# A change to a kernel

A Trainium2 kernel in Tile for eight cores. Each change is traced through the code before it is run; then its result is given, and at the end why.

## The inputs

From the reference program:

~~~python
D_MODEL = 2048
BATCH = 1
SEQ = 256
DEPTH = 1
CHUNK = 64
N_HEADS_M = 4
HEAD_DIM_M = 256
D_M = N_HEADS_M * HEAD_DIM_M
N_HEADS_SB = 8
HEAD_DIM_SB = 128
D_SB = N_HEADS_SB * HEAD_DIM_SB
CONV_W = 4
D_FF = 5632
D_PLE = 256
Q_BLOCK = 128
ALPHA = (2.0 * DEPTH) ** 0.25
BETA = (8.0 * DEPTH) ** -0.25
LN_EPS = 1e-5
NEG_BIG = -1e30
F_BIAS_LO = 3.0
F_BIAS_HI = 6.0
IN_COLS = 4 * D_M + 2 * N_HEADS_M + 3 * D_SB + 2 * D_MODEL
kernel_name = "hybrid_mlstm_stickbreaking_macaron_deepnorm"
_drawn_inputs = setup_float32
def setup_float32(seed: int = 0) -> dict:
    key = jax.random.key(0)
    ks = jax.random.split(key, 24)
    f32 = jnp.float32
    def nrm(k, shape, scale):
        return jax.random.normal(k, shape, f32) * scale
    col_scale = jnp.concatenate([
        jnp.ones((2 * D_M,), f32), jnp.full((D_M,), BETA, f32),
        jnp.ones((D_M + 2 * N_HEADS_M + 2 * D_SB,), f32), jnp.full((D_SB,), BETA, f32),
        jnp.ones((2 * D_MODEL,), f32)])
    f_bias = jnp.linspace(F_BIAS_LO, F_BIAS_HI, N_HEADS_M, dtype=f32)
    b_gates_m = jnp.concatenate([nrm(ks[5], (DEPTH, N_HEADS_M), 0.1),
                                 f_bias[None, :] + nrm(ks[6], (DEPTH, N_HEADS_M), 0.1)], axis=-1)
    return {
        "x": nrm(ks[0], (BATCH, SEQ, D_MODEL), 1.0),
        "p": nrm(ks[1], (DEPTH, BATCH, SEQ, D_PLE), 1.0),
        "ffn1_w1": nrm(ks[2], (DEPTH, D_MODEL, D_FF), D_MODEL ** -0.5),
        "ffn1_w3": nrm(ks[3], (DEPTH, D_MODEL, D_FF), D_MODEL ** -0.5),
        "ffn1_w2": nrm(ks[4], (DEPTH, D_FF, D_MODEL), BETA * D_FF ** -0.5),
        "ln1_g": 1.0 + nrm(ks[7], (DEPTH, D_MODEL), 0.02),
        "ln1_b": nrm(ks[8], (DEPTH, D_MODEL), 0.02),
        "w_in": nrm(ks[9], (DEPTH, D_MODEL, IN_COLS), D_MODEL ** -0.5) * col_scale,
        "b_gates_m": b_gates_m,
        "conv_m": nrm(ks[10], (DEPTH, CONV_W, 2 * D_M), CONV_W ** -0.5),
        "norm_m": 1.0 + nrm(ks[11], (DEPTH, D_M), 0.02),
        "w_up_m": nrm(ks[12], (DEPTH, D_M, D_MODEL), BETA * D_M ** -0.5),
        "w_up_sb": nrm(ks[13], (DEPTH, D_SB, D_MODEL), BETA * D_SB ** -0.5),
        "w_out": nrm(ks[14], (DEPTH, D_MODEL, D_MODEL), BETA * D_MODEL ** -0.5),
        "ln2_g": 1.0 + nrm(ks[15], (DEPTH, D_MODEL), 0.02),
        "ln2_b": nrm(ks[16], (DEPTH, D_MODEL), 0.02),
        "ffn2_w1": nrm(ks[17], (DEPTH, D_MODEL, D_FF), D_MODEL ** -0.5),
        "ffn2_w3": nrm(ks[18], (DEPTH, D_MODEL, D_FF), D_MODEL ** -0.5),
        "ffn2_w2": nrm(ks[19], (DEPTH, D_FF, D_MODEL), BETA * D_FF ** -0.5),
        "ln3_g": 1.0 + nrm(ks[20], (DEPTH, D_MODEL), 0.02),
        "ln3_b": nrm(ks[21], (DEPTH, D_MODEL), 0.02),
        "w_ple_gate": nrm(ks[22], (DEPTH, D_MODEL, D_MODEL), D_MODEL ** -0.5),
        "w_ple_proj": nrm(ks[23], (DEPTH, D_PLE, D_MODEL), D_PLE ** -0.5),
    }
def setup_float32(seed=0):
    import zlib
    import numpy as np
    out = dict(_drawn_inputs(seed))
    spreads = {}
    factors = {'ln1_g': 3.088,
     'ln1_b': 2.885,
     'norm_m': 8.0,
     'ln2_g': 3.022,
     'ln2_b': 3.196,
     'ln3_g': 3.201,
     'ln3_b': 3.073}
    for name, (base, spread) in spreads.items():
        noise = np.random.default_rng([zlib.crc32(name.encode()), seed]).standard_normal(out[name].shape)
        drawn = base * np.exp(spread * noise) if base else spread * noise
        out[name] = jnp.asarray(drawn.astype(out[name].dtype))
    for name, factor in factors.items():
        out[name] = (out[name] * factor).astype(out[name].dtype)
    return out
def setup_inputs():
    return {k: jnp.asarray(v).astype(jnp.bfloat16) for k, v in setup_float32(0).items()}
~~~

## The kernel

This version passes the check below.

~~~python
from concourse import mybir
import concourse.bass as bass
from concourse.masks import make_identity
BF = mybir.dt.bfloat16
F32 = mybir.dt.float32
ACT = mybir.ActivationFunctionType
ALU = mybir.AluOpType
AX = mybir.AxisListType
ALPHA = 2.0 ** 0.25
EPS = 1e-5
ALL = ("core_a", "core_b", "hbm")
GROUPS = [list(range(8))]
def input_shard_spec():
    col = (None, None, ALL)
    row = (None, ALL, None)
    return {
        "ffn1_w1": col, "ffn1_w3": col, "ffn1_w2": row,
        "ffn2_w1": col, "ffn2_w3": col, "ffn2_w2": row,
        "w_up_m": col, "w_up_sb": col, "w_out": row,
        "w_ple_gate": col, "w_ple_proj": col,
    }
def kernel(tc, ins, outs):
    from contextlib import ExitStack
    with ExitStack() as es:
        _body(tc, ins, outs, es)
class Sched:
    def __init__(self):
        self.t = 0.0
        self.ev = {}
    def fire(self, name, dt=0.0):
        self.ev[name] = self.t + dt
    def run(self, tasks):
        st = [[g, ("at", 0.0)] for g in tasks]
        while st:
            best = None
            for s in st:
                kind, v = s[1]
                r = v if kind == "at" else max([self.ev.get(n, 1e9) for n in v])
                if r <= self.t + 1e-9:
                    best = s
                    break
                if best is None or r < best[2]:
                    best = [s[0], s[1], r, s]
            if len(best) == 4:
                assert best[2] < 1e8, "stuck"
                self.t = best[2]
                best = best[3]
            try:
                kind, v = next(best[0])
            except StopIteration:
                st.remove(best)
                continue
            if kind == "pe":
                self.t += v
                best[1] = ("at", self.t)
            elif kind == "wait":
                best[1] = ("at", self.t + v)
            else:
                best[1] = ("ev", v if isinstance(v, tuple) else (v,))
def _body(tc, ins, outs, es):
    nc = tc.nc
    pid = nc.partition_id()
    ds = bass.ds
    V, S, G, T = nc.vector, nc.scalar, nc.gpsimd, nc.tensor
    ET = mybir.EngineType
    sch = Sched()
    cp = es.enter_context(tc.sbuf_pool(name="const", bufs=1))
    wp = es.enter_context(tc.sbuf_pool(name="wts", bufs=1))
    ap_ = es.enter_context(tc.sbuf_pool(name="act", bufs=1))
    xp = es.enter_context(tc.sbuf_pool(name="xch", bufs=1))
    tp = es.enter_context(tc.sbuf_pool(name="tmp", bufs=2))
    pp = es.enter_context(tc.psum_pool(name="ps", bufs=8))
    big = [xp.tile([128, 8, 512], BF, name=f"big{h}") for h in range(2)]
    ydb = [xp.tile([128, 8, 256], BF, name=f"ydb{h}") for h in range(2)]
    xgb = [xp.tile([128, 8, 256], BF, name=f"xgb{h}") for h in range(2)]
    cc = es.enter_context(tc.collective(replica_groups=GROUPS, sems=18,
                                        shared_outs=[t[:] for t in big + ydb + xgb]))
    es.enter_context(tc.manual_schedule(engines={ET.PE, ET.Activation, ET.DVE, ET.Pool}))
    semi = [0]
    def exchange(dst, src, **pat):
        sem = cc.sems[semi[0]]
        semi[0] += 1
        inc = cc.remote_dma_broadcast_einops(dst, src, remote_sem=sem, **pat)
        cc.wait_inc(sem, inc, acquire=[dst])
    def a2a(dst, src):
        exchange(dst, src, rearrange="R p S f -> S p R f")
    def ag(dst, src):
        exchange(dst, src, repeat="R p f -> S p R f")
    def psum():
        return pp.tile([128, 512], F32, tag="ps", name="ps")
    def psb():
        return pp.tile([128, 1024], BF, tag="ps", name="psb")
    def ft(shape=(128, 256)):
        return tp.tile(list(shape), F32, tag="f", name="ft", bufs=8)
    def bt_(shape=(128, 256)):
        return tp.tile(list(shape), BF, tag="b", name="bt", bufs=6)
    def cpy(eng, out, in_):
        if eng is S:
            S.copy(out, in_)
        else:
            eng.tensor_copy(out, in_)
    S.preload_act_table_set("natural_log_exp_and_others")
    inflight = []
    WINDOW = 3.4
    def dma(out, in_, us, limit=True):
        i = nc.sync.dma_start(out=out, in_=in_)
        tot = us
        for j, (p, d) in enumerate(reversed(inflight)):
            tot += d
            if tot > WINDOW and j >= 1:
                tc.add_manual_dep(i.ins, p.ins.name, mybir.DependencyInfo(
                    mybir.DependencyClass.Sync, mybir.DependencyReason.DATA), reason="bounded queue")
                break
        inflight.append((i, us))
        return i
    x = ins["x"][0]
    xr = x.rearrange("(h p) d -> p h d", p=128)
    xin = wp.tile([128, 2, 2048], BF, tag="wu", name="xin")
    class FFN:
        pass
    def alloc_ffn(n):
        f = FFN()
        f.a = wp.tile([128, 16, 704], BF, tag="w1", name="w1t")
        f.b = wp.tile([128, 16, 704], BF, tag="w3", name="w3t")
        f.c = wp.tile([128, 6, 2048], BF, tag="w2", name="w2t")
        f.tl = wp.tile([128, 16, 128], BF, tag="wtl", name="wtl")
        f.w1 = ins[f"ffn{n}_w1"][0].rearrange("(k p) f -> p k f", p=128)
        f.w3 = ins[f"ffn{n}_w3"][0].rearrange("(k p) f -> p k f", p=128)
        f.w2 = ins[f"ffn{n}_w2"][0]
        return f
    def load_g1(f, k):
        dma(f.a[:, k:k + 2, 0:384], f.w1[:, k:k + 2, 0:384], 0.6)
        dma(f.b[:, k:k + 2, 0:384], f.w3[:, k:k + 2, 0:384], 0.6)
    def load_g2(f):
        for k in range(0, 16, 4):
            dma(f.a[:, k:k + 4, 384:704], f.w1[:, k:k + 4, 384:704], 1.0)
            dma(f.b[:, k:k + 4, 384:704], f.w3[:, k:k + 4, 384:704], 1.0)
    def tail_copy(f):
        G.tensor_copy(f.tl[:, :, 0:64], f.a[:, :, 640:704])
        G.tensor_copy(f.tl[:, :, 64:128], f.b[:, :, 640:704])
    def load_w2(f):
        w2v = f.w2[0:640].rearrange("(k p) d -> p k d", p=128)
        for q in range(4):
            cs = slice(512 * q, 512 * q + 512)
            dma(f.c[0:64, 5, cs], f.w2[640:704, cs], 0.2)
            dma(f.c[:, 0:3, cs], w2v[:, 0:3, cs], 1.2)
            dma(f.c[:, 3:5, cs], w2v[:, 3:5, cs], 0.8)
    f1 = alloc_ffn(1)
    for c in range(8):
        dma(xin[:, :, 256 * c:256 * c + 256], xr[:, :, 256 * c:256 * c + 256], 0.4)
        load_g1(f1, 2 * c)
    load_g2(f1)
    load_w2(f1)
    ident = cp.tile([128, 128], BF, name="ident")
    make_identity(nc, ident[:])
    identh = cp.tile([128, 128], BF, name="identh")
    V.tensor_scalar_mul(identh[:], ident[:], 0.5)
    def const(shape, val, name, dt=F32):
        t = cp.tile(shape, dt, name=name)
        V.memset(t[:], val)
        return t
    def tri(src, name, dt, fill, base, cf, cm):
        t = cp.tile([128, 128], dt, name=name)
        G.affine_select(out=t[:], in_=src[:], compare_op=ALU.is_ge, fill=fill, base=base,
                        pattern=[[cf, 128]], channel_multiplier=cm)
        return t
    ones_n = const([128, 128], 1.0 / 2048.0, "ones_n")
    epsc = const([128, 1], EPS, "epsc")
    ones_b = const([128, 128], 1.0, "ones_b", BF)
    ones_h = const([128, 128], 1.0 / 256.0, "ones_h", BF)
    negones = const([128, 128], -1.0, "negones")
    one_r = const([1, 128], 1.0, "one_r")
    zeros = const([128, 128], 0.0, "zeros")
    zb = const([128, 128], 0.0, "zb", BF)
    onef = const([128, 128], 1.0, "onef")
    ntri = tri(negones, "ntri", F32, 0.0, 0, -1, 1)
    bigm = tri(zeros, "bigm", F32, 1e30, 0, 1, -1)
    negm = tri(zb, "negm", BF, -1e30, -1, 1, -1)
    strict = tri(onef, "strict", F32, 0.0, -1, 1, -1)
    par, hd = pid % 2, pid // 2
    base = par * 1024 + hd * 256
    prow = cp.tile([128, 128], BF, name="prow")
    V.memset(prow[:], 0.0)
    pin = ap_.tile([128, 2, 256], BF, name="pin")
    bg = cp.tile([1, 8], BF, name="bg")
    def load_params():
        q = S
        for i, nm in enumerate(("ln1_g", "ln1_b", "ln2_g", "ln2_b", "ln3_g", "ln3_b")):
            q.dma_start(out=prow[16 * i:16 * i + 16, :], in_=ins[nm][0].rearrange("(m p) -> m p", p=128))
        q.dma_start(out=prow[96:97, :], in_=ins["norm_m"][0:1, ds(pid * 128, 128)])
        for c in range(2):
            q.dma_start(out=prow[97 + 4 * c:101 + 4 * c, :], in_=ins["conv_m"][0][:, ds(base + 128 * c, 128)])
        q.dma_start(out=bg[:], in_=ins["b_gates_m"][0:1, :])
        q.dma_start(out=pin[:], in_=ins["p"][0, 0].rearrange("(h p) d -> p h d", p=128))
    load_params()
    bgd = cp.tile([1, 2], F32, name="bgd")
    pcol = cp.tile([128, 128], F32, name="pcol")
    lng = [pcol[:, 32 * i:32 * i + 16] for i in range(3)]
    lnb = [pcol[:, 32 * i + 16:32 * i + 32] for i in range(3)]
    normg = pcol[:, 96:97]
    diag = cp.tile([128, 8, 128], BF, name="diag")
    pT = ap_.tile([128, 2, 256], BF, name="pT")
    xT = wp.tile([128, 16, 256], BF, tag="wo", name="xT")
    hT = ap_.tile([128, 6, 256], BF, name="hT")
    res = [ap_.tile([128, 16, 16], F32, name=f"res{h}") for h in range(2)]
    def setup_params():
        pst = psb()
        T.transpose(pst[:, 0:128], prow[:], ident[:])
        V.tensor_copy(pcol[:], pst[:, 0:128])
        V.tensor_copy(bgd[:, 0:1], bg[:, ds(hd, 1)])
        V.tensor_copy(bgd[:, 1:2], bg[:, ds(hd + 4, 1)])
        for i in range(8):
            G.tensor_scalar_mul(diag[:, i, :], ident[:], pcol[:, 97 + i:98 + i])
        pst = psb()
        for h in range(2):
            for kk in range(2):
                T.transpose(pst[:, kk * 256 + h * 128:kk * 256 + h * 128 + 128],
                            pin[:, h, kk * 128:kk * 128 + 128], ident[:])
        V.tensor_copy(pT[:].rearrange("p k t -> p (k t)"), pst[:, 0:512])
        for h in range(2):
            V.tensor_scalar_mul(res[h][:], xT[:, :, ds(pid * 16 + 128 * h, 16)], ALPHA)
    evac_i = [0]
    def evac(out, in_):
        evac_i[0] ^= 1
        cpy(S if evac_i[0] else V, out, in_)
    srcs = [None, None]
    def y_partial(h, q, passes):
        if q == 0:
            srcs[h] = xp.tile([128, 8, 256], BF, tag=f"src{h}", name=f"src{h}")
        sv = srcs[h][:].rearrange("p s (m t) -> p m s t", t=16)
        ps = psum()
        for mm in range(4):
            pl = passes(4 * q + mm)
            for i, (l, r) in enumerate(pl):
                T.matmul(ps[:, mm * 128:mm * 128 + 128], lhsT=l, rhs=r, start=(i == 0), stop=(i == len(pl) - 1))
        for hf in range(2):
            evac(sv[:, 4 * q + 2 * hf:4 * q + 2 * hf + 2],
                 ps[:, 256 * hf:256 * hf + 256].rearrange("p (m s t) -> p m s t", m=2, s=8))
    XCH = 3.2
    def chain(h, idn, li, ev_in, ev_out):
        yield "ev", ev_in
        dst = big[h][:, :, 0:256]
        a2a(dst, srcs[h][:])
        yield "wait", XCH
        ps = psum()
        for r in range(8):
            T.matmul(ps[:, 0:256], lhsT=idn[:], rhs=dst[:, r, :], start=(r == 0), stop=(r == 7))
        z = ft()
        V.tensor_tensor(z[:], ps[:, 0:256], res[h][:].rearrange("p m t -> p (m t)"), ALU.add)
        sq = ft()
        S.activation(sq[:], z[:], ACT.Square)
        st = tp.tile([128, 32], F32, tag="st", name="st")
        V.reduce_sum(st[:, 0:16], z[:].rearrange("p (m t) -> p t m", t=16), axis=AX.X)
        V.reduce_sum(st[:, 16:32], sq[:].rearrange("p (m t) -> p t m", t=16), axis=AX.X)
        yield "pe", 1.05
        yield "wait", 1.7
        ps2 = psum()
        T.matmul(ps2[:, 0:32], lhsT=ones_n[:], rhs=st[:], start=True, stop=True)
        mv = tp.tile([128, 32], F32, tag="mv", name="mv")
        V.tensor_copy(mv[:], ps2[:, 0:32])
        var = tp.tile([128, 16], F32, tag="var", name="var")
        V.tensor_tensor(var[:], mv[:, 0:16], mv[:, 0:16], ALU.mult)
        V.tensor_tensor(var[:], mv[:, 16:32], var[:], ALU.subtract)
        S.activation(var[:], var[:], ACT.Ln, bias=epsc[:])
        S.activation(var[:], var[:], ACT.Exp, scale=-0.5)
        z3 = z[:].rearrange("p (m t) -> p m t", t=16)
        bt = lambda a: a.unsqueeze(1).broadcast_to([128, 16, 16])
        bm = lambda a: a.unsqueeze(2).broadcast_to([128, 16, 16])
        V.tensor_tensor(z3, z3, bt(mv[:, 0:16]), ALU.subtract)
        V.tensor_tensor(z3, z3, bt(var[:]), ALU.mult)
        V.tensor_tensor(z3, z3, bm(lng[li]), ALU.mult)
        xo = bt_()
        V.tensor_tensor(xo[:].rearrange("p (m t) -> p m t", t=16), z3, bm(lnb[li]), ALU.add)
        ag(xgb[h][:], xo[:])
        if li < 2:
            V.tensor_tensor(res[h][:], z3, bm(lnb[li]), ALU.add)
            V.tensor_scalar_mul(res[h][:], res[h][:], ALPHA)
        yield "pe", 0.3
        sch.fire(ev_out, 2.6 + XCH)
    xgv = [xgb[h][:].rearrange("p r (k t) -> p r k t", t=16) for h in range(2)]
    def sigmoid(e, in_):
        V.tensor_scalar(e, in_, -1.0, 80.0, ALU.mult, ALU.min)
        S.activation(e, e, ACT.Exp)
        S.activation(e, e, ACT.Ln, bias=1.0)
        S.activation(e, e, ACT.Exp, scale=-1.0)
    def silu_mul(out, p1, p3, np_, n):
        e = ft()[0:np_, 0:n]
        sigmoid(e, p1)
        V.tensor_tensor(e, p1, e, ALU.mult)
        V.tensor_tensor(out, e, p3, ALU.mult)
    def up_tile(f, rhs, t0, j):
        ps = psum()
        if j < 5:
            for i, w in enumerate((f.a, f.b)):
                for k in range(16):
                    T.matmul(ps[:, 128 * i:128 * i + 128], lhsT=w[:, k, 128 * j:128 * j + 128], rhs=rhs(k),
                             start=(k == 0), stop=(k == 15))
            silu_mul(hT[:, j, t0:t0 + 128], ps[:, 0:128], ps[:, 128:256], 128, 128)
            return 2.15
        for k in range(16):
            T.matmul(ps[:, 0:128], lhsT=f.tl[:, k, :], rhs=rhs(k), start=(k == 0), stop=(k == 15))
        silu_mul(hT[0:64, 5, t0:t0 + 128], ps[0:64, 0:128], ps[64:128, 0:128], 64, 128)
        return 1.1
    def w2_passes(f, t0):
        def passes(m):
            r = [(f.c[:, k, 128 * m:128 * m + 128], hT[:, k, t0:t0 + 128]) for k in range(5)]
            r.append((f.c[0:64, 5, 128 * m:128 * m + 128], hT[0:64, 5, t0:t0 + 128]))
            return r
        return passes
    def ffn1():
        a, b = f1.a, f1.b
        pss = [psum() for _ in range(6)]
        def xpose(c):
            pst = psb()
            for kk in range(2):
                for h in range(2):
                    T.transpose(pst[:, kk * 256 + h * 128:kk * 256 + h * 128 + 128],
                                xin[:, h, (2 * c + kk) * 128:(2 * c + kk) * 128 + 128], ident[:])
            o = xT[:, 2 * c:2 * c + 2, :].rearrange("p k t -> p (k t)")
            cpy(V, o[:, 0:256], pst[:, 0:256])
            cpy(S, o[:, 256:512], pst[:, 256:512])
        xpose(0)
        for c in range(8):
            if c < 7:
                xpose(c + 1)
            for k in (2 * c, 2 * c + 1):
                for j in range(3):
                    for i, w in enumerate((a, b)):
                        T.matmul(pss[2 * j + i][:, 0:256], lhsT=w[:, k, 128 * j:128 * j + 128], rhs=xT[:, k, :],
                                 start=(k == 0), stop=(k == 15))
            yield "pe", 2.0
        for j in range(3):
            silu_mul(hT[:, j, :], pss[2 * j][:, 0:256], pss[2 * j + 1][:, 0:256], 128, 256)
        pss = [psum() for _ in range(4)]
        for k in range(16):
            for j in range(3, 5):
                for i, w in enumerate((a, b)):
                    T.matmul(pss[2 * (j - 3) + i][:, 0:128], lhsT=w[:, k, 128 * j:128 * j + 128], rhs=xT[:, k, 0:128],
                             start=(k == 0), stop=(k == 15))
        for j in range(3, 5):
            silu_mul(hT[:, j, 0:128], pss[2 * (j - 3)][:, 0:128], pss[2 * (j - 3) + 1][:, 0:128], 128, 128)
        tail_copy(f1)
        yield "pe", 4.3
        setup_params()
        yield "pe", up_tile(f1, lambda k: xT[:, k, 128:256], 128, 3)
        yield "pe", up_tile(f1, lambda k: xT[:, k, 0:128], 0, 5)
        pA, pB = w2_passes(f1, 0), w2_passes(f1, 128)
        rb = lambda k: xT[:, k, 128:256]
        for q in range(4):
            y_partial(0, q, pA)
            yield "pe", 1.65
            if q == 1:
                yield "pe", up_tile(f1, rb, 128, 4)
        sch.fire("y1A", 0.4)
        yield "pe", up_tile(f1, rb, 128, 5)
        for q in range(4):
            y_partial(1, q, pB)
            yield "pe", 1.65
        sch.fire("y1B", 0.4)
        sch.fire("ffn1_done")
    w_in = ins["w_in"][0].rearrange("(k p) f -> p k f", p=128)
    wif8 = wp.tile([128, 16, 8], BF, name="wif8")
    wif = wp.tile([128, 16, 33], BF, name="wif")
    ws = wp.tile([128, 2, 16, 256], BF, tag="ws", name="ws")
    wsb = wp.tile([128, 3, 16, 128], BF, name="wsb")
    dma(wif8[:], w_in[:, :, 4096:4104], 0.9)
    for i in range(2):
        for k in range(0, 16, 4):
            dma(ws[:, i, k:k + 4], w_in[:, k:k + 4, ds(base + 2048 * i, 256)], 0.8)
    for i, off in enumerate((4104, 5128, 6152)):
        for k in range(0, 16, 4):
            dma(wsb[:, i, k:k + 4], w_in[:, k:k + 4, ds(pid * 128 + off, 128)], 0.73)
    W = FFN()
    def loads2():
        yield "ev", "ffn1_done"
        W.wg = wp.tile([128, 2, 16, 256], BF, tag="w2", name="wg")
        for i, off in enumerate((7176, 9224)):
            for k in range(0, 16, 4):
                dma(W.wg[:, i, k:k + 4], w_in[:, k:k + 4, ds(pid * 256 + off, 256)], 0.8)
        W.wu = wp.tile([128, 2, 8, 256], BF, tag="wu", name="wu")
        for i, nm in enumerate(("w_up_m", "w_up_sb")):
            wv = ins[nm][0].rearrange("(k p) c -> p k c", p=128)
            for k in range(0, 8, 4):
                dma(W.wu[:, i, k:k + 4], wv[:, k:k + 4], 0.8)
        W.wo = wp.tile([128, 2, 2048], BF, tag="wo", name="wo")
        wov = ins["w_out"][0].rearrange("(k p) c -> p k c", p=128)
        for k in range(2):
            for q in range(2):
                dma(W.wo[:, k, 1024 * q:1024 * q + 1024], wov[:, k, 1024 * q:1024 * q + 1024], 0.8)
        sch.fire("mixw")
        yield "ev", "gates_done"
        W.f2 = alloc_ffn(2)
        for k in range(0, 16, 2):
            load_g1(W.f2, k)
        load_g2(W.f2)
        load_w2(W.f2)
        W.wpg = wp.tile([128, 16, 256], BF, tag="ws", name="wpg")
        wpgv = ins["w_ple_gate"][0].rearrange("(k p) c -> p k c", p=128)
        for k in range(0, 16, 4):
            dma(W.wpg[:, k:k + 4], wpgv[:, k:k + 4], 0.8)
        W.wpp = wp.tile([128, 2, 256], BF, name="wpp")
        dma(W.wpp[:], ins["w_ple_proj"][0].rearrange("(k p) c -> p k c", p=128), 0.4)
        sch.fire("f2w")
    pre = ap_.tile([128, 2, 260], BF, name="pre")
    carry = ap_.tile([1, 2], F32, name="carry")
    ucol = ap_.tile([128, 2], F32, name="ucol")
    qk = [ap_.tile([128, 2, 2, 128], BF, name=f"qk{h}") for h in range(2)]
    vfull = ap_.tile([128, 2, 2, 128], BF, name="vfull")
    svt = ap_.tile([128, 2, 128], BF, name="svt")
    skT = ap_.tile([128, 256], BF, name="skT")
    sqT = [ap_.tile([128, 128], BF, name=f"sqT{h}") for h in range(2)]
    og = ap_.tile([128, 2, 128], F32, name="og")
    sg = [ap_.tile([128, 2, 256], F32, name=f"sg{h}") for h in range(2)]
    mbs = [ap_.tile([128, 256], F32, tag="mb", name=f"mb{h}") for h in range(1)]
    ysrc = [xp.tile([128, 2, 128], BF, name=f"ys{h}") for h in range(2)]
    def setup_mixer():
        V.memset(wif[:], 0.0)
        V.tensor_copy(wif[:, :, 0:1], wif8[:, :, ds(hd, 1)])
        V.tensor_copy(wif[:, :, 32:33], wif8[:, :, ds(hd + 4, 1)])
        V.memset(pre[:, :, 0:4], 0.0)
    def proj(h, w, ps):
        for k in range(16):
            T.matmul(ps, lhsT=w(k), rhs=xgv[h][:, :, k, :], start=(k == 0), stop=(k == 15))
    def gates_if(h, ps):
        g4 = tp.tile([1, 8, 128], F32, tag="g4", name="g4", bufs=1)
        r = lambda i: g4[:, i, :]
        V.tensor_scalar_add(r(0), ps[0:1, 0:128], bgd[:, 0:1])
        V.tensor_scalar_add(r(1), ps[32:33, 0:128], bgd[:, 1:2])
        S.activation(r(2), r(1), ACT.Abs)
        S.activation(r(2), r(2), ACT.Exp, scale=-1.0)
        S.activation(r(2), r(2), ACT.Ln, bias=1.0)
        V.scalar_tensor_tensor(r(3), r(1), 0.0, r(2), ALU.min, ALU.subtract)
        V.tensor_tensor_scan(r(4), r(3), zeros[0:1, :], 0.0 if h == 0 else carry[:, 0:1], ALU.add, ALU.add)
        V.tensor_tensor(r(5), r(0), r(4), ALU.subtract)
        V.tensor_tensor_scan(r(6), r(5), r(5), -3.0e38 if h == 0 else carry[:, 1:2], ALU.max, ALU.max)
        V.tensor_tensor(r(7), r(4), r(6), ALU.add)
        if h == 0:
            V.tensor_copy(carry[:, 0:1], g4[:, 4, 127:128])
            V.tensor_copy(carry[:, 1:2], g4[:, 6, 127:128])
        return g4
    def gates_bcast(h, g4):
        ps2 = psum()
        T.matmul(ps2[:, 0:256], lhsT=one_r[:], rhs=g4[:, 6:8, :], start=True, stop=True)
        T.matmul(ps2[:, 256:257], lhsT=g4[:, 5, :], rhs=one_r[:, 0:1], start=True, stop=True)
        V.tensor_copy(ucol[:, h:h + 1], ps2[:, 256:257])
        mb = ap_.tile([128, 256], F32, tag="mb", name="mb")
        V.tensor_copy(mb[:, 0:128], ps2[:, 0:128])
        V.tensor_scalar(mb[:, 128:256], ps2[:, 128:256], -1.0, 80.0, ALU.mult, ALU.min)
        return mb
    def front(h):
        yield "ev", f"x1{'AB'[h]}"
        if h == 0:
            setup_mixer()
        t0 = 128 * h
        src = xp.tile([128, 4, 128], BF, tag=f"qs{h}", name=f"qs{h}")
        ps = psum()
        for i in range(2):
            proj(h, lambda k: ws[:, 0, k, 128 * i:128 * i + 128], ps[:, 128 * i:128 * i + 128])
        V.tensor_copy(pre[:, :, 4 + t0:4 + t0 + 128], ps[:, 0:256].rearrange("p (i t) -> p i t", i=2))
        yield "pe", 2.15
        ps = psum()
        for i in range(2):
            proj(h, lambda k: ws[:, 1, k, 128 * i:128 * i + 128], ps[:, 128 * i:128 * i + 128])
        S.copy(src[:, 2:4, :].rearrange("p a b -> p (a b)"), ps[:, 0:256])
        ps2 = psum()
        for i in range(2):
            for j in range(4):
                T.matmul(ps2[:, 128 * i:128 * i + 128], lhsT=diag[:, 4 * i + j, :],
                         rhs=pre[:, i, t0 + 1 + j:t0 + 1 + j + 128], start=(j == 0), stop=(j == 3))
        e = ft()
        sigmoid(e[:], ps2[:, 0:256])
        V.tensor_tensor(src[:, 0:2, :].rearrange("p a b -> p (a b)"), ps2[:, 0:256], e[:], ALU.mult)
        ag(big[h][:], src[:].rearrange("p a b -> p (a b)"))
        yield "pe", 2.7
        sch.fire(f"qk{h}", 1.2 + XCH + 0.7)
        ps = psum()
        proj(h, lambda k: wif[:, k, :], ps[0:33, 0:128])
        g4 = gates_if(h, ps)
        W.g4 = g4
        yield "pe", 1.1
        sch.fire(f"g4{h}", 3.0)
        ps = psum()
        for i in range(2):
            proj(h, lambda k: wsb[:, i, k, :], ps[:, 128 * i:128 * i + 128])
        S.mul(sqT[h][:], ps[:, 0:128], 128.0 ** -0.5)
        V.tensor_copy(skT[:, t0:t0 + 128], ps[:, 128:256])
        yield "pe", 2.15
        sch.fire(f"sqk{h}", 0.4)
        ps = psum()
        proj(h, lambda k: wsb[:, 2, k, :], ps[:, 0:128])
        vT = bt_()
        S.copy(vT[:, 0:128], ps[:, 0:128])
        yield "pe", 1.1
        yield "wait", 0.4
        pst = psb()
        T.transpose(pst[:, 0:128], vT[:, 0:128], ident[:])
        S.copy(svt[:, h, :], pst[:, 0:128])
        yield "pe", 0.07
        sch.fire(f"sv{h}", 0.4)
    def sb_attn(h):
        yield "ev", f"sqk{h}"
        n = h + 1
        w = 128 * n
        ps = psum()
        for s in range(n):
            T.matmul(ps[:, 128 * s:128 * s + 128], lhsT=skT[:, 128 * s:128 * s + 128], rhs=sqT[h][:], start=True, stop=True)
        t1 = ft()
        S.activation(t1[:, 0:w], ps[:, 0:w], ACT.Abs)
        S.activation(t1[:, 0:w], t1[:, 0:w], ACT.Exp, scale=-1.0)
        S.activation(t1[:, 0:w], t1[:, 0:w], ACT.Ln, bias=1.0)
        sp = ft()
        V.scalar_tensor_tensor(sp[:, 0:w], ps[:, 0:w], 0.0, t1[:, 0:w], ALU.max, ALU.add)
        dg = slice(128 * h, 128 * h + 128)
        V.tensor_tensor(sp[:, dg], sp[:, dg], strict[:], ALU.mult)
        yield "pe", 0.15
        yield "wait", 2.4
        pe = psum()
        for s in range(n):
            o = pe[:, 128 * s:128 * s + 128]
            T.matmul(o, lhsT=skT[:, 128 * s:128 * s + 128], rhs=sqT[h][:], start=True, stop=False)
            if s == h:
                T.matmul(o, lhsT=ident[:], rhs=negm[:], start=False, stop=False)
            for s2 in range(s + 1, n):
                T.matmul(o, lhsT=negones[:], rhs=sp[:, 128 * s2:128 * s2 + 128], start=False, stop=False)
            T.matmul(o, lhsT=ntri[:], rhs=sp[:, 128 * s:128 * s + 128], start=False, stop=True)
        att = bt_()
        S.activation(att[:, 0:w], pe[:, 0:w], ACT.Exp)
        yield "pe", 0.4 + 0.7 * h
        sch.fire(f"att{h}", 0.6)
        yield "ev", (f"att{h}", f"sv{h}")
        py = psum()
        for s in range(n):
            T.matmul(py[:, 0:128], lhsT=svt[:, s, :], rhs=att[:, 128 * s:128 * s + 128], start=(s == 0), stop=(s == n - 1))
        S.copy(ysrc[h][:, 1, :], py[:, 0:128])
        yield "pe", 0.15
        sch.fire(f"ysb{h}", 0.3)
    def m_attn(h):
        n = h + 1
        w = 128 * n
        yield "ev", f"g4{h}"
        mb = gates_bcast(h, W.g4)
        D = ft()
        dm = ft((128, 128))
        V.tensor_tensor(dm[:], mb[:, 0:128], bigm[:], ALU.add)
        for s in range(n):
            S.activation(D[:, 128 * s:128 * s + 128], dm[:] if s == h else mb[:, 0:128], ACT.Exp,
                         bias=ucol[:, s:s + 1], scale=-1.0)
        em = ft((128, 128))
        S.activation(em[:], mb[:, 128:256], ACT.Exp)
        yield "pe", 0.4
        yield "ev", f"qk{h}"
        own = big[h][:].rearrange("p r (i c t) -> p r i c t", i=2, c=2)[:, ds(hd * 2, 2)]
        V.tensor_copy(qk[h][:], own[:, :, 0])
        vT = bt_()
        V.tensor_copy(vT[:], own[:, 0:1, 1].rearrange("p a c t -> p (a c t)"))
        sigmoid(og[:, h, :], big[h][:].rearrange("p r (i t) -> p (r i) t", i=4)[
            :, ds(hd * 8 + 6 + par, 1), :].rearrange("p a t -> p (a t)"))
        ps = psum()
        for s in range(n):
            for c in range(2):
                T.matmul(ps[:, 128 * s:128 * s + 128], lhsT=qk[s][:, 1, c, :], rhs=qk[h][:, 0, c, :],
                         start=(c == 0), stop=(c == 1))
        pst = psb()
        for c in range(2):
            T.transpose(pst[:, 128 * c:128 * c + 128], vT[:, 128 * c:128 * c + 128], ident[:])
        P = bt_()
        V.scalar_tensor_tensor(P[:, 0:w], ps[:, 0:w], 1.0 / 16.0, D[:, 0:w], ALU.mult, ALU.mult)
        S.copy(vfull[:, h].rearrange("p c t -> p (c t)"), pst[:, 0:256])
        yield "pe", 0.5
        yield "wait", 0.7
        pn = psum()
        for s in range(n):
            T.matmul(pn[:, 0:128], lhsT=ones_b[:], rhs=P[:, 128 * s:128 * s + 128], start=(s == 0), stop=(s == n - 1))
        for c in range(2):
            for s in range(n):
                T.matmul(pn[:, 128 + 128 * c:256 + 128 * c], lhsT=vfull[:, s, c, :], rhs=P[:, 128 * s:128 * s + 128],
                         start=(s == 0), stop=(s == n - 1))
        dn = ft((128, 128))
        V.scalar_tensor_tensor(dn[:], pn[:, 0:128], -1.0, em[:], ALU.mult, ALU.max)
        V.tensor_tensor(dn[:], dn[:], pn[:, 0:128], ALU.max)
        V.reciprocal(dn[:], dn[:])
        hh = tp.tile([128, 2, 2, 128], BF, tag="hh", name="hh", bufs=1)
        V.tensor_tensor(hh[:, 0], pn[:, 128:384].rearrange("p (c t) -> p c t", c=2),
                        dn[:].unsqueeze(1).broadcast_to([128, 2, 128]), ALU.mult)
        V.tensor_tensor(hh[:, 1], hh[:, 0], hh[:, 0], ALU.mult)
        yield "pe", 0.4
        yield "wait", 1.7
        pm = psum()
        for i in range(2):
            for c in range(2):
                T.matmul(pm[:, 128 * i:128 * i + 128], lhsT=ones_h[:], rhs=hh[:, i, c, :], start=(c == 0), stop=(c == 1))
        mv = ft()
        V.tensor_copy(mv[:], pm[:, 0:256])
        var = ft((128, 128))
        V.tensor_tensor(var[:], mv[:, 0:128], mv[:, 0:128], ALU.mult)
        V.tensor_tensor(var[:], mv[:, 128:256], var[:], ALU.subtract)
        S.activation(var[:], var[:], ACT.Ln, bias=epsc[:])
        S.activation(var[:], var[:], ACT.Exp, scale=-0.5)
        hc = ft((128, 128))
        V.tensor_tensor(hc[:], hh[:, 0, ds(par, 1), :].rearrange("p a t -> p (a t)"), mv[:, 0:128], ALU.subtract)
        V.tensor_tensor(hc[:], hc[:], og[:, h, :], ALU.mult)
        V.scalar_tensor_tensor(ysrc[h][:, 0, :], hc[:], normg, var[:], ALU.mult, ALU.mult)
        yield "pe", 0.3
        sch.fire(f"ym{h}", 1.8)
        yield "ev", (f"ym{h}", f"ysb{h}")
        ag(ydb[h][:], ysrc[h][:].rearrange("p a b -> p (a b)"))
        sch.fire(f"y{h}", XCH)
    def ggates(h):
        yield "ev", ("mixw", f"x1{'AB'[h]}")
        for i in range(2):
            ps = psum()
            for c in range(2):
                proj(h, lambda k: W.wg[:, i, k, 128 * c:128 * c + 128], ps[:, 128 * c:128 * c + 128])
            sigmoid(sg[h][:, i], ps[:, 0:256])
            yield "pe", 2.15
        sch.fire(f"gg{h}", 0.8)
        if h == 1:
            sch.fire("gates_done")
    def back(h):
        yield "ev", (f"y{h}", f"gg{h}")
        yd = ydb[h][:].rearrange("p r (i t) -> p r i t", i=2)
        mg = bt_()
        t1, t2 = ft(), ft()
        pu = [psum(), psum()]
        for i in range(2):
            for c in range(2):
                for r in range(8):
                    T.matmul(pu[i][:, 128 * c:128 * c + 128], lhsT=W.wu[:, i, r, 128 * c:128 * c + 128],
                             rhs=yd[:, r, i, :], start=(r == 0), stop=(r == 7))
            V.tensor_tensor((t1, t2)[i][:], pu[i][:, 0:256], sg[h][:, i], ALU.mult)
        V.tensor_tensor(mg[:], t1[:], t2[:], ALU.add)
        yield "pe", 2.15
        yield "wait", 1.1
        for q in range(4):
            y_partial(h, q, lambda m: [(W.wo[:, k, 128 * m:128 * m + 128], mg[:, 128 * k:128 * k + 128]) for k in range(2)])
            yield "pe", 0.55
        sch.fire(f"y2{'AB'[h]}", 0.4)
    def up2(h, js, ev):
        yield "ev", ("f2w", f"x2{'AB'[h]}", ev)
        for j in js:
            if j == 3 and h == 0:
                tail_copy(W.f2)
            yield "pe", up_tile(W.f2, lambda k: xgv[h][:, :, k, :], 128 * h, j)
        sch.fire(f"up{h}{js[-1]}", 0.5)
    def w2out(h, ev):
        yield "ev", (f"up{h}5", ev)
        p = w2_passes(W.f2, 128 * h)
        for q in range(4):
            y_partial(h, q, p)
            yield "pe", 1.65
        sch.fire(f"y3{'AB'[h]}", 0.4)
    ppj = ap_.tile([128, 2, 256], F32, name="ppj")
    def pproj():
        yield "ev", "f2w"
        for c in range(2):
            ps = psum()
            for k in range(2):
                T.matmul(ps[:, 0:256], lhsT=W.wpp[:, k, 128 * c:128 * c + 128], rhs=pT[:, k, :], start=(k == 0), stop=(k == 1))
            S.copy(ppj[:, c, :], ps[:, 0:256])
        yield "pe", 0.5
    def ple(h):
        yield "ev", f"x3{'AB'[h]}"
        tok = slice(128 * h, 128 * h + 128)
        xg = xgv[h]
        ps = psum()
        for c in range(2):
            for k in range(16):
                T.matmul(ps[:, 128 * c:128 * c + 128], lhsT=W.wpg[:, k, 128 * c:128 * c + 128], rhs=xg[:, :, k, :],
                         start=(k == 0), stop=(k == 15))
        xs = ft((128, 2, 128))
        V.tensor_copy(xs[:].rearrange("p c (r t) -> p r c t", t=16), xg[:, :, ds(pid * 2, 2), :])
        e = ft((128, 2, 128))
        sigmoid(e[:].rearrange("p c t -> p (c t)"), ps[:, 0:256])
        V.tensor_tensor(e[:], ppj[:, :, tok], e[:], ALU.mult)
        oT = bt_((128, 2, 128))
        V.tensor_tensor(oT[:], e[:], xs[:], ALU.add)
        yield "pe", 2.15
        yield "wait", 1.5
        pt = psb()
        for c in range(2):
            T.transpose(pt[:, 128 * c:128 * c + 128], oT[:, c, :], ident[:])
        os_ = bt_()
        V.tensor_copy(os_[:], pt[:, 0:256])
        od = big[h][:, :, 0:256]
        ag(od, os_[:])
        nc.sync.dma_start(out=outs[0][0][tok, :].rearrange("t (r c) -> t r c", r=8), in_=od)
        yield "pe", 0.1
    sch.fire("start")
    sch.run([
        loads2(),
        chain(0, identh, 0, "y1A", "x1A"), chain(1, identh, 0, "y1B", "x1B"),
        chain(0, ident, 1, "y2A", "x2A"), chain(1, ident, 1, "y2B", "x2B"),
        chain(0, identh, 2, "y3A", "x3A"), chain(1, identh, 2, "y3B", "x3B"),
        m_attn(0), sb_attn(0), m_attn(1), sb_attn(1),
        back(0), back(1),
        ple(0), ple(1), pproj(),
        ffn1(), front(0), front(1), ggates(0), ggates(1),
        up2(0, range(6), "start"), up2(1, range(3), "start"), w2out(0, "start"),
        up2(1, range(3, 6), "up12"), w2out(1, "start"),
    ])
    print("estimated", sch.t)
~~~

## The check

Each version is built for the chip and then run in the instruction-level simulator with its race detector on. The run must end, and the outputs must be finite and agree with the reference within bounds. A version can fail by a data race, a semaphore race, a deadlock, NaN or inf, wrong values, a read of memory that it has not written, or a refusal by the build. The simulator fills memory that was never written with NaN and refuses most reads of bytes that still belong to an earlier tile. Tile gives a tile its slot at its first write; tiles of one tag take their slots in the order in which the code first writes them, while other ready work may be reordered; a deadlock over slots is found when the kernel is built. The race detector takes semaphore waits and drains, with what follows from them, as order. Queue order serves between TensorE's matmuls and transposes, except in the row-tile case below; on another engine it does not order a compute instruction's write after an earlier compute instruction's read, whatever the distance. It also counts as data races, when nothing orders them, two engines on one PSUM bank and 32-partition quadrant, reads included; two matmuls from different row tiles of one tiling mode into one bank and quadrant; and two Pool instructions in which different Q7 cores both read or both write the same 16 partitions, the cores being counted from each operand's start partition. A wait on an engine's compute instruction covers its earlier compute instructions. Most reads of SBUF or PSUM bytes last written under another tensor's name are refused, padding included.

## Change 1, to the kernel above

~~~diff
--- before.py
+++ after.py
@@ -120,14 +120,17 @@
         pass
     def alloc_ffn(n):
         f = FFN()
-        f.a = wp.tile([128, 16, 704], BF, tag="w1", name="w1t")
-        f.b = wp.tile([128, 16, 704], BF, tag="w3", name="w3t")
-        f.c = wp.tile([128, 6, 2048], BF, tag="w2", name="w2t")
+        ta, tc_ = ("wA", "wC") if n == 1 else ("wC", "wA")
+        f.a = wp.tile([128, 16, 704], BF, tag=ta, name="w1t")
+        f.b = wp.tile([128, 16, 704], BF, tag="wB", name="w3t")
+        f.c = wp.tile([128, 6, 2048], BF, tag=tc_, name="w2t") if n == 1 else None
         f.tl = wp.tile([128, 16, 128], BF, tag="wtl", name="wtl")
         f.w1 = ins[f"ffn{n}_w1"][0].rearrange("(k p) f -> p k f", p=128)
         f.w3 = ins[f"ffn{n}_w3"][0].rearrange("(k p) f -> p k f", p=128)
         f.w2 = ins[f"ffn{n}_w2"][0]
         return f
+    def zero_pad(f):
+        G.memset(f.c[64:128, 5, :], 0.0)
     def load_g1(f, k):
         dma(f.a[:, k:k + 2, 0:384], f.w1[:, k:k + 2, 0:384], 0.6)
         dma(f.b[:, k:k + 2, 0:384], f.w3[:, k:k + 2, 0:384], 0.6)
@@ -151,6 +154,7 @@
         load_g1(f1, 2 * c)
     load_g2(f1)
     load_w2(f1)
+    zero_pad(f1)
     ident = cp.tile([128, 128], BF, name="ident")
     make_identity(nc, ident[:])
     identh = cp.tile([128, 128], BF, name="identh")
@@ -169,10 +173,10 @@
     ones_b = const([128, 128], 1.0, "ones_b", BF)
     ones_h = const([128, 128], 1.0 / 256.0, "ones_h", BF)
     negones = const([128, 128], -1.0, "negones")
-    one_r = const([1, 128], 1.0, "one_r")
     zeros = const([128, 128], 0.0, "zeros")
     zb = const([128, 128], 0.0, "zb", BF)
     onef = const([128, 128], 1.0, "onef")
+    one_r = onef[0:1, :]
     ntri = tri(negones, "ntri", F32, 0.0, 0, -1, 1)
     bigm = tri(zeros, "bigm", F32, 1e30, 0, 1, -1)
     negm = tri(zb, "negm", BF, -1e30, -1, 1, -1)
@@ -184,7 +188,7 @@
     pin = ap_.tile([128, 2, 256], BF, name="pin")
     bg = cp.tile([1, 8], BF, name="bg")
     def load_params():
-        q = S
+        q = G
         for i, nm in enumerate(("ln1_g", "ln1_b", "ln2_g", "ln2_b", "ln3_g", "ln3_b")):
             q.dma_start(out=prow[16 * i:16 * i + 16, :], in_=ins[nm][0].rearrange("(m p) -> m p", p=128))
         q.dma_start(out=prow[96:97, :], in_=ins["norm_m"][0:1, ds(pid * 128, 128)])
@@ -202,6 +206,7 @@
     pT = ap_.tile([128, 2, 256], BF, name="pT")
     xT = wp.tile([128, 16, 256], BF, tag="wo", name="xT")
     hT = ap_.tile([128, 6, 256], BF, name="hT")
+    V.memset(hT[64:128, 5, :], 0.0)
     res = [ap_.tile([128, 16, 16], F32, name=f"res{h}") for h in range(2)]
     def setup_params():
         pst = psb()
@@ -304,8 +309,7 @@
     def w2_passes(f, t0):
         def passes(m):
             r = [(f.c[:, k, 128 * m:128 * m + 128], hT[:, k, t0:t0 + 128]) for k in range(5)]
-            r.append((f.c[0:64, 5, 128 * m:128 * m + 128], hT[0:64, 5, t0:t0 + 128]))
-            return r
+            return r + [(f.c[:, 5, 128 * m:128 * m + 128], hT[:, 5, t0:t0 + 128])]
         return passes
     def ffn1():
         a, b = f1.a, f1.b
@@ -349,10 +353,10 @@
         for q in range(4):
             y_partial(0, q, pA)
             yield "pe", 1.65
-            if q == 1:
-                yield "pe", up_tile(f1, rb, 128, 4)
         sch.fire("y1A", 0.4)
+        yield "pe", up_tile(f1, rb, 128, 4)
         yield "pe", up_tile(f1, rb, 128, 5)
+        sch.fire("up_done")
         for q in range(4):
             y_partial(1, q, pB)
             yield "pe", 1.65
@@ -371,35 +375,41 @@
         for k in range(0, 16, 4):
             dma(wsb[:, i, k:k + 4], w_in[:, k:k + 4, ds(pid * 128 + off, 128)], 0.73)
     W = FFN()
-    def loads2():
-        yield "ev", "ffn1_done"
-        W.wg = wp.tile([128, 2, 16, 256], BF, tag="w2", name="wg")
-        for i, off in enumerate((7176, 9224)):
-            for k in range(0, 16, 4):
-                dma(W.wg[:, i, k:k + 4], w_in[:, k:k + 4, ds(pid * 256 + off, 256)], 0.8)
-        W.wu = wp.tile([128, 2, 8, 256], BF, tag="wu", name="wu")
+    W.wu = wp.tile([128, 2, 8, 256], BF, tag="wu", name="wu")
+    def loads_up():
         for i, nm in enumerate(("w_up_m", "w_up_sb")):
             wv = ins[nm][0].rearrange("(k p) c -> p k c", p=128)
             for k in range(0, 8, 4):
                 dma(W.wu[:, i, k:k + 4], wv[:, k:k + 4], 0.8)
+    def loads2():
+        yield "ev", "up_done"
+        loads_up()
+        W.wpp = wp.tile([128, 2, 256], BF, name="wpp")
+        dma(W.wpp[:], ins["w_ple_proj"][0].rearrange("(k p) c -> p k c", p=128), 0.4)
+        W.wg = wp.tile([128, 2, 16, 256], BF, tag="wA", name="wg")
+        for i, off in enumerate((7176, 9224)):
+            for k in range(0, 16, 4):
+                dma(W.wg[:, i, k:k + 4], w_in[:, k:k + 4, ds(pid * 256 + off, 256)], 0.8)
         W.wo = wp.tile([128, 2, 2048], BF, tag="wo", name="wo")
         wov = ins["w_out"][0].rearrange("(k p) c -> p k c", p=128)
         for k in range(2):
             for q in range(2):
                 dma(W.wo[:, k, 1024 * q:1024 * q + 1024], wov[:, k, 1024 * q:1024 * q + 1024], 0.8)
         sch.fire("mixw")
-        yield "ev", "gates_done"
+        yield "ev", "ffn1_done"
         W.f2 = alloc_ffn(2)
         for k in range(0, 16, 2):
             load_g1(W.f2, k)
         load_g2(W.f2)
-        load_w2(W.f2)
+        yield "ev", "ws_done"
         W.wpg = wp.tile([128, 16, 256], BF, tag="ws", name="wpg")
         wpgv = ins["w_ple_gate"][0].rearrange("(k p) c -> p k c", p=128)
         for k in range(0, 16, 4):
             dma(W.wpg[:, k:k + 4], wpgv[:, k:k + 4], 0.8)
-        W.wpp = wp.tile([128, 2, 256], BF, name="wpp")
-        dma(W.wpp[:], ins["w_ple_proj"][0].rearrange("(k p) c -> p k c", p=128), 0.4)
+        yield "ev", "gates_done"
+        W.f2.c = wp.tile([128, 6, 2048], BF, tag="wA", name="w2t2")
+        load_w2(W.f2)
+        zero_pad(W.f2)
         sch.fire("f2w")
     pre = ap_.tile([128, 2, 260], BF, name="pre")
     carry = ap_.tile([1, 2], F32, name="carry")
@@ -422,26 +432,26 @@
         for k in range(16):
             T.matmul(ps, lhsT=w(k), rhs=xgv[h][:, :, k, :], start=(k == 0), stop=(k == 15))
     def gates_if(h, ps):
-        g4 = tp.tile([1, 8, 128], F32, tag="g4", name="g4", bufs=1)
+        g4 = tp.tile([1, 6, 128], F32, tag="g4", name="g4", bufs=1)
         r = lambda i: g4[:, i, :]
         V.tensor_scalar_add(r(0), ps[0:1, 0:128], bgd[:, 0:1])
         V.tensor_scalar_add(r(1), ps[32:33, 0:128], bgd[:, 1:2])
         S.activation(r(2), r(1), ACT.Abs)
         S.activation(r(2), r(2), ACT.Exp, scale=-1.0)
         S.activation(r(2), r(2), ACT.Ln, bias=1.0)
-        V.scalar_tensor_tensor(r(3), r(1), 0.0, r(2), ALU.min, ALU.subtract)
-        V.tensor_tensor_scan(r(4), r(3), zeros[0:1, :], 0.0 if h == 0 else carry[:, 0:1], ALU.add, ALU.add)
-        V.tensor_tensor(r(5), r(0), r(4), ALU.subtract)
-        V.tensor_tensor_scan(r(6), r(5), r(5), -3.0e38 if h == 0 else carry[:, 1:2], ALU.max, ALU.max)
-        V.tensor_tensor(r(7), r(4), r(6), ALU.add)
+        V.scalar_tensor_tensor(r(1), r(1), 0.0, r(2), ALU.min, ALU.subtract)
+        V.tensor_tensor_scan(r(3), r(1), zeros[0:1, :], 0.0 if h == 0 else carry[:, 0:1], ALU.add, ALU.add)
+        V.tensor_tensor(r(0), r(0), r(3), ALU.subtract)
+        V.tensor_tensor_scan(r(4), r(0), r(0), -3.0e38 if h == 0 else carry[:, 1:2], ALU.max, ALU.max)
+        V.tensor_tensor(r(5), r(3), r(4), ALU.add)
         if h == 0:
-            V.tensor_copy(carry[:, 0:1], g4[:, 4, 127:128])
-            V.tensor_copy(carry[:, 1:2], g4[:, 6, 127:128])
+            V.tensor_copy(carry[:, 0:1], g4[:, 3, 127:128])
+            V.tensor_copy(carry[:, 1:2], g4[:, 4, 127:128])
         return g4
     def gates_bcast(h, g4):
         ps2 = psum()
-        T.matmul(ps2[:, 0:256], lhsT=one_r[:], rhs=g4[:, 6:8, :], start=True, stop=True)
-        T.matmul(ps2[:, 256:257], lhsT=g4[:, 5, :], rhs=one_r[:, 0:1], start=True, stop=True)
+        T.matmul(ps2[:, 0:256], lhsT=one_r, rhs=g4[:, 4:6, :], start=True, stop=True)
+        T.matmul(ps2[:, 256:257], lhsT=g4[:, 0, :], rhs=one_r[:, 0:1], start=True, stop=True)
         V.tensor_copy(ucol[:, h:h + 1], ps2[:, 256:257])
         mb = ap_.tile([128, 256], F32, tag="mb", name="mb")
         V.tensor_copy(mb[:, 0:128], ps2[:, 0:128])
@@ -473,6 +483,8 @@
         ag(big[h][:], src[:].rearrange("p a b -> p (a b)"))
         yield "pe", 2.7
         sch.fire(f"qk{h}", 1.2 + XCH + 0.7)
+        if h == 1:
+            sch.fire("ws_done")
         ps = psum()
         proj(h, lambda k: wif[:, k, :], ps[0:33, 0:128])
         g4 = gates_if(h, ps)
@@ -693,9 +705,9 @@
         chain(0, identh, 2, "y3A", "x3A"), chain(1, identh, 2, "y3B", "x3B"),
         m_attn(0), sb_attn(0), m_attn(1), sb_attn(1),
         back(0), back(1),
-        ple(0), ple(1), pproj(),
+        ple(0), ple(1),
         ffn1(), front(0), front(1), ggates(0), ggates(1),
         up2(0, range(6), "start"), up2(1, range(3), "start"), w2out(0, "start"),
-        up2(1, range(3, 6), "up12"), w2out(1, "start"),
+        up2(1, range(3, 6), "up12"), w2out(1, "start"), pproj(),
     ])
     print("estimated", sch.t)
~~~

### Trace

1. Diff, in order.
 - `alloc_ffn`: tags w1/w3/w2 become wA/wB/wC. n=1 puts a in wA and c in wC; n=2 puts a in wC, with c deferred to wA.
 - `zero_pad`: new Pool memset of `f.c[64:128, 5, :]`, called for f1 before `make_identity` and for f2 after `load_w2`.
 - `one_r`: now the view `onef[0:1, :]`.
 - `load_params`: queue moves from S to G.
 - `hT[64:128, 5, :]`: new V memset.
 - `w2_passes`: the last pass takes 128 rows instead of 64.
 - `ffn1`: up tile 4 moves behind the A partials; new event up_done.
 - `loads2`: wu, wpp, wg and wo load at up_done, f2.a/f2.b at ffn1_done, wpg at ws_done, f2.c at gates_done.
 - `gates_if`/`gates_bcast`: g4 shrinks from 8 rows to 6.
 - `pproj`: goes last in the task list.

2. Does SBUF still fit? Bytes per partition:
 - const: 8032 (with one_r gone and three small tiles rounded to 32).
 - wts: wu 8192, wA 24576, wB 22528, wC 24576, wtl 4096, wif8 256, wif 1056, ws 16384, wsb 12288, wo 8192, wpp 1024 = 123168.
 - act: 21088. xch: 16384+8192+8192+8192+1024+2048 = 44032.
 - tmp: 8192+3072+640+3072+1024 = 16000.
 - Total: 212320. The Trainium skill's SBUF page gives about 208 KiB usable, 212992 bytes. The growth is 2048-512-1024 = 512. It fits by 672.

3. Are slots reused too early?
 - wA: f1.a is last read by `up_tile(f1, rb, 128, 4)`; tile 5 reads `f.tl`. Both precede `sch.fire("up_done")`, so wg follows. f2.c follows `gates_done`, fired after the last wg matmul.
 - wC: f1.c is last read by `y_partial(1, 3, pB)`, before ffn1_done.
 - wo: xT is last read by up tile 5 of the second half; setup_params is earlier.
 - wu: xin is read only in `xpose`.
 - ws: `ws_done` fires after both ws projections of h=1.
 - Every release is written ahead of the next first write, so program order itself completes. No slot cycle appears.

4. Do the padded matmuls read unwritten bytes? Rows 64..127 of c are zeroed by `G.memset(f.c[64:128, 5, :], 0.0)` under the c tile's own name, for f1 and again for f2. Rows 0..63 come from the `f.c[0:64, 5, cs]` DMAs, q=0..3, covering 2048 columns. `V.memset(hT[64:128, 5, :], 0.0)` covers both token halves; `silu_mul` writes only `hT[0:64, 5, ...]`, so the pad survives into FFN2. The products are 0·0. Values hold.

5. Is the g4 renumbering right? r(2) reads r(1) through Abs before r(1) becomes min(r1,0)-r2. The cumulative sum is r(3), u is r(0), the running max is r(4) and their sum r(5). Carries use rows 3 and 4; the broadcast uses rows 4:6 and row 0. All match the old 4, 5, 6, 7. `one_r[:, 0:1]` slices a [1,128] view written by V's memset of onef. Legal.

6. Could `W.g4` be overwritten before `m_attn(0)` takes it? Counting from the end of the A partials, with chain(0) taking 1.05 and 0.3 of PE time, y1B is ready near 0.4+2.15+1.1+6.6+1.05+0.3 = 11.6 and x1A near 17.0. front(0)'s gates end near 23.3 and g40 fires near 26.3. x1B is near 25.3, so front(1)'s gates end after 31. `m_attn(0)` also stands earlier in the list, so h=0's g4 is consumed first.

7. Is ppj written before `ple(0)`? pproj waits on f2w, fired right after gates_done. It is last in priority, so it takes any PE gap. At the latest, up2(1, 3..5) fires `up15` 0.5 ahead, leaving a gap that pproj fills before x3A, about 12 after y3A. Its wpp is loaded early. Ordered.

8. Parameters on G: DRAM to SBUF, bf16 to bf16, dynamic offsets on DRAM only. A plain DMA on the Pool queue is allowed. `V.memset(prow[:], 0.0)` is a tracked write ahead of the DMAs into prow.

9. Pool neighbours of the new memset. In the passing kernel the printed Pool compute operands, `tri`, `tail_copy` and `diag`, all start at partition 0 and cover 128, so core k always meets partitions 16k..16k+15. The new operand `f.c[64:128, 5, :]` starts at 64. Counted from the operand's start, core 0 writes 64..79, core 1 80..95, core 2 96..111 and core 3 112..127. Does a neighbouring Pool instruction write those partitions with other cores? A full-width write such as `ntri` puts core 4 on 64..79 through core 7 on 112..127. Different cores thus write the same four groups of 16 partitions. The check's rule names partitions and includes reads against reads, so shared bytes are not needed.

10. Is there a wait between them? zero_pad(f1) comes first on Pool. The body of `make_identity` is not printed. If it begins with a Pool write to ident, that write shares no bytes with c. If it uses no Pool, `G.affine_select(out=t[:], in_=src[:], ...)` for ntri waits on V's memset of negones, and V has not waited on Pool's memset of c. PE first consumes c much later. c shares no tile access with ident or ntri. The Trainium skill's GPSIMD page says consecutive Pool instructions are no barrier between Q7 cores: a core starts its next share as soon as it ends its own. Queue order therefore gives nothing, and the first full-width Pool write after zero_pad stays unordered with it.

11. zero_pad(f2) has the same shape. Before it, Pool's diag work was awaited by PE's convolutions, and the memset waits for PE to release wg, so that side is ordered. After it, `tail_copy(W.f2)` writes partitions 0..127 and waits on the DMAs of f2.a and f2.b, plus PE for the old tl, none of which follows the memset. A second unordered pair.

12. Weighing. Space, slots, values, event order and written bytes close. The open fault is the Pool memset starting at partition 64, beside full-width Pool writes with no semaphore between. It is met first at the start of the kernel, on every schedule. The remaining doubt is whether Tile adds a Pool-to-Pool wait on its own; no printed line supplies one. The forecast is a reported data race.

Verdict before the run: it fails with a data race (chance of passing: 32 in 100).

### Result

The version passed the check.

## Why change 1 passed

A near version was refused by the build:

~~~text
ValueError: Not enough space for pool "tmp" with 16.625 kb per partition, max_allocated=0 in MemoryType.SB. There was 15.625 kb per partition left
Pool allocated at kernel.py:85
~~~

From that version to this one:

~~~diff
--- before.py
+++ after.py
@@ -174,8 +174,8 @@
     ones_h = const([128, 128], 1.0 / 256.0, "ones_h", BF)
     negones = const([128, 128], -1.0, "negones")
-    one_r = const([1, 128], 1.0, "one_r")
     zeros = const([128, 128], 0.0, "zeros")
     zb = const([128, 128], 0.0, "zb", BF)
     onef = const([128, 128], 1.0, "onef")
+    one_r = onef[0:1, :]
     ntri = tri(negones, "ntri", F32, 0.0, 0, -1, 1)
     bigm = tri(zeros, "bigm", F32, 1e30, 0, 1, -1)
@@ -433,5 +433,5 @@
             T.matmul(ps, lhsT=w(k), rhs=xgv[h][:, :, k, :], start=(k == 0), stop=(k == 15))
     def gates_if(h, ps):
-        g4 = tp.tile([1, 8, 128], F32, tag="g4", name="g4", bufs=1)
+        g4 = tp.tile([1, 6, 128], F32, tag="g4", name="g4", bufs=1)
         r = lambda i: g4[:, i, :]
         V.tensor_scalar_add(r(0), ps[0:1, 0:128], bgd[:, 0:1])
@@ -440,17 +440,17 @@
         S.activation(r(2), r(2), ACT.Exp, scale=-1.0)
         S.activation(r(2), r(2), ACT.Ln, bias=1.0)
-        V.scalar_tensor_tensor(r(3), r(1), 0.0, r(2), ALU.min, ALU.subtract)
-        V.tensor_tensor_scan(r(4), r(3), zeros[0:1, :], 0.0 if h == 0 else carry[:, 0:1], ALU.add, ALU.add)
-        V.tensor_tensor(r(5), r(0), r(4), ALU.subtract)
-        V.tensor_tensor_scan(r(6), r(5), r(5), -3.0e38 if h == 0 else carry[:, 1:2], ALU.max, ALU.max)
-        V.tensor_tensor(r(7), r(4), r(6), ALU.add)
+        V.scalar_tensor_tensor(r(1), r(1), 0.0, r(2), ALU.min, ALU.subtract)
+        V.tensor_tensor_scan(r(3), r(1), zeros[0:1, :], 0.0 if h == 0 else carry[:, 0:1], ALU.add, ALU.add)
+        V.tensor_tensor(r(0), r(0), r(3), ALU.subtract)
+        V.tensor_tensor_scan(r(4), r(0), r(0), -3.0e38 if h == 0 else carry[:, 1:2], ALU.max, ALU.max)
+        V.tensor_tensor(r(5), r(3), r(4), ALU.add)
         if h == 0:
-            V.tensor_copy(carry[:, 0:1], g4[:, 4, 127:128])
-            V.tensor_copy(carry[:, 1:2], g4[:, 6, 127:128])
+            V.tensor_copy(carry[:, 0:1], g4[:, 3, 127:128])
+            V.tensor_copy(carry[:, 1:2], g4[:, 4, 127:128])
         return g4
     def gates_bcast(h, g4):
         ps2 = psum()
-        T.matmul(ps2[:, 0:256], lhsT=one_r[:], rhs=g4[:, 6:8, :], start=True, stop=True)
-        T.matmul(ps2[:, 256:257], lhsT=g4[:, 5, :], rhs=one_r[:, 0:1], start=True, stop=True)
+        T.matmul(ps2[:, 0:256], lhsT=one_r, rhs=g4[:, 4:6, :], start=True, stop=True)
+        T.matmul(ps2[:, 256:257], lhsT=g4[:, 0, :], rhs=one_r[:, 0:1], start=True, stop=True)
         V.tensor_copy(ucol[:, h:h + 1], ps2[:, 256:257])
         mb = ap_.tile([128, 256], F32, tag="mb", name="mb")
~~~

The place closest to breaking is SBUF space, and the rule comes from the builder's message. Moving the weights to `wA`, `wB` and `wC` makes two slots 24576 bytes instead of one: 22528+22528+24576 = 69632 becomes 24576+22528+24576 = 71680, a growth of 2048.

In the near version `tmp` needs 8192+3072+640+1024+4096 = 17024 bytes, the message's 16.625 kb, while 15.625 kb (16000) is left. It is short by 1024.

`g4 = tp.tile([1, 6, 128], F32, ...)` saves 1024, bringing `tmp` to exactly 16000. `one_r = onef[0:1, :]` drops a 512-byte constant, so 16512 is left and 512 stay free. The g4 cut alone would leave nothing over (not run).

Six rows suffice because dead rows are reused: `r(1)` is overwritten only after Abs has read it, and `r(0)` becomes u. Carries (rows 3 and 4) and broadcast (`g4[:, 4:6, :]`, `g4[:, 0, :]`) follow the renumbering. `one_r` keeps the value 1.0.

The padding also holds: `zero_pad` and `V.memset(hT[64:128, 5, :], 0.0)` write what the 128-row pass reads.

For the Pool memset starting at partition 64, no race was reported; the printed lines do not fix why, and this settles nothing about the chip.

The trace in hindsight. Steps 9 to 11 led to the wrong forecast. Step 9's core count and its reading of the check's rule follow the printed words, and step 10's "Queue order therefore gives nothing" agrees with the skill page; the unsupported steps are step 10's "stays unordered with it" and step 11's "A second unordered pair", which turn a possible hazard into an unordered pair. The code does show that `f.c[64:128, 5, :]`, `ident`, `ntri` and `f.tl` are different tiles, so no value is exchanged between these writes, though the check's rule as printed does not ask for that. Whether a wait separates them was not established, yet step 12 has the fault met "on every schedule", while itself leaving open whether Tile adds a wait.

Step 10 also left out that `V.tensor_scalar_mul(identh[:], ident[:], 0.5)` makes V wait for `ident` before `V.memset` of negones. If Pool wrote `ident`, that wait covers the earlier `zero_pad`, so `ntri` is ordered; only the `ident` write itself would remain.

Step 2 closed the true risk, but its margin of 672 is too large: the message implies 512, so 160 bytes lie outside the printed tiles or the assumed limit of 212992. Its tile sums recount correctly, as do step 5's rows.

To carry over. To carry over: when pool tags are merged, total each tag at its `bufs` times its largest tile and check that the remainder still holds the last pool; here dead scratch rows and a duplicate constant covered the shortage. A Pool operand that starts at another partition is a question to answer with a wait, and an unresolved one is a doubt, not an established race.
